# Transformer block with banded attention, pooling branch and gated feed-forward, sequence-sharded

A Trainium2 kernel in raw Bass for eight cores, and a series of changes to it. Each change is traced through the code, then its result is given.

Each of eight cores handles 2048 tokens plus a halo: it normalises and transposes them into feature-major `hT` and `hTh`, runs banded attention and a pooling branch, projects out, and finishes with a gated feed-forward. The Python code records a `Node` for each instruction or group of instructions, with its predecessors in `after`. `schedule` picks an order per engine from a cost model. SBUF buffers and PSUM banks are shared through `Ring` objects: a `Tile` takes a slot at its first use and gives it back once the nodes passed to `free` are done. TensorE does matmuls and transposes into eight PSUM banks, ACT, DVE and Pool do the elementwise work, and data dependencies between engines are named in `after` lists.

## The inputs

The reference program's inputs, by name, type and shape, before any split over the cores:

~~~text
x: float32 [1, 16384, 1024]
g_pre_mix: float32 [1, 1024]
w_in: float32 [1, 1024, 4608]
w_pool_mix: float32 [1, 4, 64, 64]
pool_scale: float32 [1, 256]
w_proj_attn: float32 [1, 256, 1024]
w_proj_pool: float32 [1, 256, 1024]
w_out: float32 [1, 1024, 1024]
g_post_mix: float32 [1, 1024]
g_pre_ffn: float32 [1, 1024]
w_gate_up: float32 [1, 1024, 5632]
w_down: float32 [1, 2816, 1024]
g_post_ffn: float32 [1, 1024]
~~~

## The kernel

This version passes the check below. Parts that the changes do not touch are left out, as marked.

~~~python
import ml_dtypes
import numpy as np
import concourse.bass as bass
import concourse.mybir as mybir
from concourse.bass_utils import run_bass_kernel_spmd
F32 = mybir.dt.float32
BF16 = mybir.dt.bfloat16
AF = mybir.ActivationFunctionType
ALU = mybir.AluOpType
NCORES = 8
S = 16384
D = 1024
T = S // NCORES
NT = T // 128
FF = 2816
NJ = FF // 128
EPS = 1e-6
KB = 1024
LATE = 400
SOON = -200
ARENA_BASE = 18432
ARENA_BYTES = 229376 - ARENA_BASE
class Ring:
    def __init__(self, prog, views, units, fifo=True, follow=()):
        self.prog = prog
        self.fifo = fifo
        self.made = 0
        self.given = 0
        self.views = views
        self.units = units
        self.follow = [n.idx for n in follow]
        self.dsem = [None] * len(views)
        self.dsem_out = [None] * len(views)
    def new(self):
        return Tile(self)
class Unit:
    def __init__(self):
        self.owner = None
        self.free_at = 0.0
        self.old = []
class Tile:
    def __init__(self, ring):
        self.ring = ring
        self.seq = ring.made
        ring.made += 1
        self.slot = None
        self.last = []
        self.left = 0
        self.pre = ()
        self.tok = None
        ring.prog.tiles.append(self)
    def free(self, *toks):
        for n in toks:
            if n not in self.last:
                self.last.append(n)
                self.left += 1
                n.gives.append(self)
    @property
    def ap(self):
        return View(self, lambda v: v)
    def __getitem__(self, k):
        return View(self, lambda v: v[k])
class View:
    def __init__(self, tile, fn):
        self.tile = tile
        self.fn = fn
    def resolve(self, slot=None):
        return self.fn(self.tile.ring.views[self.tile.slot if slot is None else slot])
    def __getitem__(self, k):
        return View(self.tile, lambda v, f=self.fn: f(v)[k])
    def fap(self, dims):
        return View(self.tile, lambda v, f=self.fn: fap(f(v), dims))
    def rearrange(self, *a, **k):
        return View(self.tile, lambda v, f=self.fn: f(v).rearrange(*a, **k))
    def bitcast(self, *a):
        return View(self.tile, lambda v, f=self.fn: f(v).bitcast(*a))
class Node:
    __slots__ = ("idx", "eng", "items", "after", "succ", "cost", "prio", "dma", "sem", "tiles", "gives", "dst", "start", "finish", "tick", "nin", "ready", "table", "port")
class Proc:
    def __init__(self, idx, sem):
        self.idx = idx
        self.sem = sem
        self.count = 0
        self.snaps = {}
        self.prior = None
def fap(ap, dims):
    if isinstance(ap, View):
        return ap.fap(dims)
    return bass.AP(tensor=ap.tensor, offset=ap.offset, ap=[ap.ap[0]] + [tuple(d) for d in dims])
class Eng:
    def __init__(self, prog, name):
        self.prog = prog
        self.name = name
        self.proc = prog.new_proc("p_" + name)
        self.ops = []
        self.meta = []
        self.seen = {}
        self.free = 0.0
        self.ready = []
        self.table = None
        self.open = None
    def group(self, after=()):
        return Group(self, after)
    def call(self, method, *args, after=(), **kw):
        n = self.open
        if n is None:
            n = self.prog.node(self)
        aps = [a for a in args if isinstance(a, (bass.AP, View))]
        aps = [kw[k] for k in ("out",) if k in kw] + aps + [a for k, a in kw.items() if k != "out" and isinstance(a, (bass.AP, View))]
        n.items.append((method, args, kw))
        n.after.update(a.idx for a in after if a is not None)
        self.prog.place_of(n, aps)
        n.cost += op_cost(self.name, method, aps, kw)
        n.port |= self.name == "vector" and sum(not in_psum(a) and nelem(peek(a)) > 1 for a in aps[1:]) > 1
        if method == "activation" and TABLES.get(kw["func"]):
            n.table = TABLES[kw["func"]]
        return n
    def dma(self, out, in_, sem=None, after=(), ahead=150):
        n = self.prog.node(self)
        n.items.append(("dma_start", (), dict(out=out, in_=in_)))
        n.after.update(a.idx for a in after if a is not None)
        self.prog.place_of(n, [out, in_])
        o, i = peek(out), peek(in_)
        n.dma = max(nbytes(o), nbytes(i))
        n.cost = 0.55 if self.name == "gpsimd" else 0.06
        n.dst = out if isinstance(out, View) else in_
        n.sem = sem
        n.prio -= ahead
        if sem is not None:
            if sem.prior is not None:
                n.after.add(sem.prior)
            sem.prior = n.idx
        return n
    def __getattr__(self, method):
        if method.startswith("_"):
            raise AttributeError(method)
        return lambda *a, **k: self.call(method, *a, **k)
class Group:
    def __init__(self, eng, after):
        self.eng = eng
        self.after = after
    def __enter__(self):
        n = self.eng.open = self.eng.prog.node(self.eng)
        n.after.update(a.idx for a in self.after if a is not None)
        return n
    def __exit__(self, *a):
        self.eng.open = None
def peek(a):
    return a.resolve(0) if isinstance(a, View) else a
def in_psum(a):
    return type(peek(a).tensor).__name__.startswith("PSum")
def nelem(ap):
    n = 1
    for _, c in list(ap.ap)[1:]:
        n *= int(c)
    return n
def nbytes(ap):
    return nelem(ap) * int(list(ap.ap)[0][1]) * (2 if ap.dtype == BF16 else 4)
def unit_step(ap):
    d = [x for x in list(ap.ap)[1:] if int(x[1]) > 1]
    return not d or int(d[-1][0]) in (0, 1)
TABLES = {AF.Exp: ("exp", "ln"), AF.Tanh: ("exp",), AF.Ln: ("ln",), AF.Silu: ("silu",), AF.Sqrt: ("sqrt",)}
def op_cost(eng, method, aps, kw):
    n = nelem(peek(aps[0]))
    if eng == "tensor":
        if method == "transpose":
            return 0.09
        rows = int(list(peek(aps[1]).ap)[0][1])
        return max(n * (0.00024 if rows <= 32 else 0.000422), 0.03)
    strided = not all(unit_step(peek(a)) for a in aps)
    if eng == "scalar":
        n = max(n, nelem(peek(aps[1])))
        return 0.19 + 0.00086 * n
    if eng == "vector":
        if method == "reciprocal" or kw.get("op") == ALU.divide:
            return 0.1 + 0.00645 * n
        if all(peek(a).dtype == BF16 and not in_psum(a) for a in aps):
            return 0.12 + 0.00060 * n
        return 0.12 + (0.00170 if strided else 0.00110) * n
    return 0.17 + (0.0040 if strided else 0.0021) * n
class Prog:
    def __init__(self, nc):
        self.nc = nc
        self.procs = []
        self._ctx = []
        self.nodes = []
        self.tiles = []
        self.nsb = 0
        self.bias = 0
        self.pe = Eng(self, "tensor")
        self.act = Eng(self, "scalar")
        self.dve = Eng(self, "vector")
        self.pool = Eng(self, "gpsimd")
        self.sp = Eng(self, "sync")
        self.engs = [self.pe, self.act, self.dve, self.pool, self.sp]
    def new_proc(self, name):
        cm = self.nc.semaphore(name)
        h = cm.__enter__()
        self._ctx.append(cm)
        p = Proc(len(self.procs), h)
        self.procs.append(p)
        return p
    def sb(self, name, shape, dtype, off):
        esz = 2 if dtype == BF16 else 4
        n = 1
        for s_ in shape[1:]:
            n *= s_
        assert off % 32 == 0, (name, off)
        assert off + n * esz <= ARENA_BYTES, (name, off, n * esz, ARENA_BYTES)
        self.nsb += 1
        return self.nc.alloc_sbuf_tensor_at("%s_%d" % (name, self.nsb), list(shape), dtype, offset=ARENA_BASE + off)
    def ring(self, name, shape, dtype, offs, fifo=True, follow=()):
        full = tuple(slice(None) for _ in shape)
        return Ring(self, [self.sb("%s%d" % (name, i), shape, dtype, o)[full] for i, o in enumerate(offs)], [Unit() for _ in offs], fifo, follow)
    def node(self, eng):
        n = Node()
        n.idx = len(self.nodes)
        n.eng = eng
        n.items, n.tiles, n.gives = [], [], []
        n.after, n.succ = set(), []
        n.cost, n.dma, n.sem, n.table, n.dst = 0.0, 0, None, None, None
        n.prio = n.idx + self.bias
        n.port = False
        self.nodes.append(n)
        return n
    def place_of(self, n, aps):
        for x in aps:
            if isinstance(x, View) and x.tile not in n.tiles:
                n.tiles.append(x.tile)
                n.after.update(x.tile.ring.follow)
    LAT = 0.1
    SELF = 0.06
    DMA_RATE = 0.26e6
    DMA_HEAD = 1.4
    DMA_TAIL = 1.6
    TOL = 0.12
    LOOK = 48
    BACKLOG = 6.0
    def place(self, vt):
        best = None
        if vt.ring.fifo and vt.seq != vt.ring.given:
            return None
        for i, u in enumerate(vt.ring.units):
            us = u if isinstance(u, tuple) else (u,)
            if any(x.owner is not None for x in us):
                continue
            t = max(x.free_at for x in us)
            if best is None or t < best[0] - 1e-9:
                best = (t, i)
        return best
    def earliest(self, n):
        t = n.ready
        if n.port:
            t = max(t, self.pool.free)
        elif n.eng is self.pool and not n.dma:
            t = max(t, self.port_free)
        if n.dma:
            t = max(t, self.dma_free - self.BACKLOG)
        for vt in n.tiles:
            if vt.slot is None:
                p = self.place(vt)
                if p is None:
                    return None
                if p[0] > t:
                    t = p[0]
        return t
    def fill(self, until):
        e, (ring, make) = self.pe, self.filler
        vt = ring.new()
        p = self.place(vt)
        start = max(e.free, p[0]) if p else until
        count = int((until - start - 0.35) / 0.216)
        if count < 2:
            return
        n = self.node(e)
        make(n, vt, count)
        vt.slot, vt.last = p[1], [n]
        n.tiles, n.nin = [vt], 0
        units = ring.units[vt.slot]
        vt.pre = [m for x in units for m in x.old]
        n.start = start
        e.free = start + n.cost
        n.finish = e.free + 0.12
        for x in units:
            x.free_at, x.old = n.finish + self.LAT, [n]
        self.order.append(n)
    def schedule(self):
        nodes = self.nodes
        for n in nodes:
            n.nin = len(n.after)
            n.ready = 0.0
            for d in n.after:
                nodes[d].succ.append(n.idx)
        for n in nodes:
            if n.nin == 0:
                n.eng.ready.append(n)
        for e in self.engs:
            e.ready.sort(key=lambda n: n.prio)
        self.dma_free = 0.0
        self.port_free = 0.0
        self.order = []
        import bisect
        left = len(nodes)
        while left:
            pick = None
            for e in self.engs:
                best = None
                look = self.LOOK
                for n in e.ready:
                    t = self.earliest(n)
                    if t is None:
# ... lines 312 to 315 left out
                    if t <= e.free + self.TOL:
                        best = (max(t, e.free), n)
                        break
                    if best is None or t < best[0] - 1e-9:
                        best = (t, n)
                if best is not None and (pick is None or best[0] < pick[0] - 1e-9):
                    pick = best
            if pick is None:
# ... lines 324 to 327 left out
            if e is self.pe and e.free > 0.0 and t > e.free + 1.0:
                self.fill(t)
                t = max(t, e.free)
            left -= 1
            e.ready.remove(n)
# ... lines 333 to 342 left out
            n.start = t
            cost = n.cost
            if n.table is not None and e.table not in n.table:
                cost += 1.3
                e.table = n.table[0]
            e.free = t + cost
# ... lines 349 to 374 left out
    def dma_sem(self, n):
        if n.sem is not None:
            return n.sem
        tile = n.dst.tile
        sems = tile.ring.dsem if n.items[0][2]["out"] is n.dst else tile.ring.dsem_out
        if sems[tile.slot] is None:
            sems[tile.slot] = self.new_proc("r%d" % len(self.procs))
        return sems[tile.slot]
# ... lines 383 to 426 left out
    def finish(self, last):
        e, need = self.sp, {}
        for n in last:
            need[n.tick[0]] = max(need.get(n.tick[0], 0), n.tick[1])
        for p, v in need.items():
            if e.seen.get(p, 0) < v:
                e.meta.append(("wait", p, v))
                e.ops.append(lambda q, s=self.procs[p].sem, v=v: q.wait_ge(s, v))
# ... lines 435 to 463 left out
                def body(q, e=e):
                    for f in e.ops:
                        f(q)
# ... lines 467 to 469 left out
def build_program():
    nc = bass.Bass("TRN2", target_bir_lowering=False)
    def din(name, shape, dt=F32):
        return nc.dram_tensor(name, list(shape), dt, kind="ExternalInput").ap()
# ... lines 474 to 492 left out
    out_d = nc.dram_tensor("out", [T, D], F32, kind="ExternalOutput").ap()
    x1s_d = nc.dram_tensor("x1s", [T, D], F32, kind="Internal").ap()
    P = Prog(nc)
    pe, act, dve, pool, sp = P.pe, P.act, P.dve, P.pool, P.sp
    pscm = nc.psum_tensor("ps", [128, 8, 512], F32)
    ps = pscm.__enter__()
    bank = [Unit() for _ in range(8)]
    def singles(ids):
        return Ring(P, [ps[:, b, :] for b in ids], [(bank[b],) for b in ids], False)
    def pairs(ids, fifo=False):
        return Ring(P, [ps[:, b:b + 2, :] for b in ids], [(bank[b], bank[b + 1]) for b in ids], fifo)
# ... lines 504 to 507 left out
    def take(nbytes):
        nonlocal o
        r = o
        o += (nbytes + 63) // 64 * 64
        return r
# ... lines 513 to 523 left out
    R_HT = take(32 * KB)
# ... lines 525 to 554 left out
    UX = R2 + 36 * KB
    UL = 528
# ... lines 557 to 564 left out
    def x_load(i):
        src, ring = (xo, xst) if i < NT else (xh, xsth)
        j = i % NT
        t = ring.new()
        t.tok = sp.dma(t[:, :], src[j * 128:(j + 1) * 128, :])
        sp_x.append(t.tok)
        return t
    tab_order = [4, 5, 6, 7, 0, 1, 2, 3, 4, 5, 6, 7]
    tab_t = []
    def tab(n):
        while len(tab_t) < min(n + 2, len(tab_order)):
            t = tabs.new()
            t.tok = sp.dma(t[:, :, :], tab_d[tab_order[len(tab_t)]], ahead=250, after=sp_x[-1:])
            tab_t.append(t)
        return tab_t[n]
    d_wq2, d_wk2 = [], []
    xt = [x_load(0)]
    d_small = act.dma(small[:, :], small_d[:, :], dsem("d_small"))
    d_ident = act.dma(ident[:, :], ident_d[:, :], dsem("d_ident"))
    xt += [x_load(i) for i in range(1, 4)]
    for c in range(2):
# ... lines 586 to 592 left out
    m_warm = dve.memset(warm_t[:, :], 1.0)
    act.activation(out=warm_t[:, 1:2], in_=warm_t[:, 0:1], func=AF.Sqrt, after=[m_warm])
    m_half = dve.memset(nhalf[:, :], -0.5)
    v_gains = dve.tensor_scalar(out=gains[:, :], in0=small[:, 0:16], scalar1=32.0, scalar2=None, op0=ALU.mult, after=[d_small])
    v_psc = dve.tensor_scalar(out=psc[:, :], in0=small[:, 16:18], scalar1=0.5, scalar2=None, op0=ALU.mult, after=[d_small])
    m_mix = dve.memset(wmixb[:, :, :], 0.0)
    m_v2 = dve.memset(v2[:, :, :, 1:5:3, :], 2.0)
    def warm(n, vt, count):
        n.after.add(d_ident.idx)
        n.cost = 0.216 * count
        for _ in range(count):
            n.items.append(("matmul", (vt[:, :], ident[:, :], fap(ident[:, :], [(0, 4), (1, 128)])), dict(start=True, stop=True)))
    P.filler = (any1, warm)
    def rstd(src, junk_ring, after, by_dve=False, by_pool=False):
        s_, j = st.new(), junk_ring.new()
        if by_dve:
            sq = dve.scalar_tensor_tensor(out=j[:, :], in0=src, scalar=1.0, in1=src, op0=ALU.mult, op1=ALU.mult, accum_out=s_[:, 0:1], after=after)
        else:
            sq = act.activation(out=j[:, :], in_=src, func=AF.Square, accum_out=s_[:, 0:1], after=after)
        j.free(sq)
        if by_pool:
            e = pool.tensor_scalar(out=s_[:, 0:1], in0=s_[:, 0:1], scalar1=D * EPS, scalar2=None, op0=ALU.add, after=[sq])
            s_.tok = pool.tensor_tensor(out=s_[:, 1:2], in0=s_[:, 0:1], in1=nhalf[:, :], op=ALU.pow, after=[e, m_half])
        else:
            e = act.activation(out=s_[:, 0:1], in_=s_[:, 0:1], func=AF.Sqrt, scale=1.0, bias=D * EPS, after=[sq])
            s_.tok = dve.reciprocal(out=s_[:, 1:2], in_=s_[:, 0:1], after=[e])
        return s_, sq
    def to_feature_major(src, rs, ring, xb, gain, dst, after, war):
        cp = act.activation(out=xb[:, :], in_=src, func=AF.Copy, scale=rs[:, 1:2], after=[rs.tok] + after)
        rs.free(cp)
        b = ring.new()
        psb = b.ap.bitcast(BF16).rearrange("p (k t) -> p k t", k=8)
        with pe.group([cp, d_ident]) as tr:
            for k in range(8):
                pe.transpose(out=psb[:, k, :], in_=xb[:, k * 128:(k + 1) * 128], identity=ident[:, :])
        xb.free(tr)
        h = dve.tensor_tensor(out=dst, in0=psb, in1=gain.unsqueeze(2).to_broadcast([128, 8, 128]), op=ALU.mult, after=[tr, v_gains] + war)
        b.free(h)
        return cp, h
    def mm8(out, lhs, rhs, nk=8, after=(), claim=()):
        with pe.group(after) as n:
            for t in claim:
                n.tiles.append(t)
                n.after.update(t.ring.follow)
            for k in range(nk):
                pe.matmul(out, lhs(k), rhs(k), start=(k == 0), stop=(k == nk - 1))
        return n
    def rope(ring, wa, wb, rhs, tn, dst_a, dst_b, view, after, war=(), n=512, t0=0):
        tb = tab(tn)
        b = ring.new()
        cos, sin = tb[:, 0, t0:t0 + n], tb[:, 1, t0:t0 + n]
        ma = mm8(b[:, 0, 0:n], wa, rhs, after=after)
        mb = mm8(b[:, 1, 0:n], wb, rhs, after=after)
        done = []
        for dst, fa, fb, op in ((dst_a, cos, sin, ALU.subtract), (dst_b, sin, cos, ALU.add)):
            t = rt.new()
            va = dve.tensor_tensor(out=t[:, 0, 0:n], in0=b[:, 0, 0:n], in1=fa, op=ALU.mult, after=[ma, tb.tok])
            vb = dve.tensor_tensor(out=t[:, 1, 0:n], in0=b[:, 1, 0:n], in1=fb, op=ALU.mult, after=[mb, tb.tok])
            w = pool.tensor_tensor(out=dst, in0=view(t[:, 0, 0:n]), in1=view(t[:, 1, 0:n]), op=op, after=[va, vb] + list(war))
            t.free(w)
            b.free(va, vb)
            tb.free(va, vb)
            done.append(w)
        return [ma, mb], done
    def v_block(ring, wv, tok, dst, after, war=()):
        b = ring.new()
        m = mm8(b[:, 0:256], tok, wv, after=after)
        c = act.activation(out=fap(dst, [(192, 2), (128, 2), (1, 64)]), in_=b[:, 0:256].rearrange("p (g e d) -> p g e d", g=2, e=2), func=AF.Copy, after=[m] + list(war))
        b.free(c)
        return m, c
    v_r = lambda t: t.rearrange("p (a r) -> p r a", r=16)
    v_rho = lambda t: t.rearrange("p (j rho) -> p rho j", rho=4)
    v_col = lambda t: t.rearrange("p (a m rho) -> p rho m a", m=4, rho=4)
    v_id = lambda t: t
    h_ok = [None] * (2 * NT)
    hT_mm = [[] for _ in range(4)]
    hTh_mm, x_cp, xs_tr = [], [], []
    q2_mm, k2_mm, v2_mm = [], [], []
    q2_w, k2_w, v2_w = [], [], []
    def qk2_unit(kind, s, halo):
        w, src = (wq2 if kind == "q" else wk2), (hTh if halo else hT)
        slot = 0 if halo else 1
        if kind == "q":
# ... lines 676 to 678 left out
        h0 = 4 * s + NT * halo
        mm, done = rope(any2, lambda k: w[:, 0, k, :], lambda k: w[:, 1, k, :], lambda k: src[:, k, s * 512:(s + 1) * 512], s + 4 * halo, da, db, v_r,
                        after=h_ok[h0:h0 + 4] + (d_wq2 if kind == "q" else d_wk2))
        (q2_mm if kind == "q" else k2_mm).extend(mm)
        (hTh_mm if halo else hT_mm[s]).extend(mm)
        (q2_w if kind == "q" else k2_w).extend(done)
    def v2_unit(r, halo):
        src = hTh if halo else hT
        m, c = v_block(any1, lambda k: wv2[:, k, :], lambda k: src[:, k, r:2048:16], v2[:, r, 0 if halo else 1, :, :],
                       after=h_ok[NT * halo:NT * halo + NT] + [d_wv2])
        v2_mm.append(m)
        v2_w.append(c)
        for q in ([hTh_mm] if halo else hT_mm):
            q.append(m)
    d_w01 = {}
    for i in range(2 * NT):
        P.bias = SOON
        halo = i >= NT
        t = xt.pop(0)
        rs, sq = rstd(t[:, :], junk, [t.tok], i < 8 and i % 2 == 1)
        j = (i % NT) * 128
        cp, h_ok[i] = to_feature_major(t[:, :], rs, any1, xsb.new(), gpre, (hTh if halo else hT)[:, :, j:j + 128], [],
                                       x_cp[:NT] if halo else [])
        t.free(cp)
        x_cp.append(cp)
        if halo and i + 5 < 2 * NT:
            xt.append(x_load(i + 5))
        P.bias = 0
        if i % 4 == 3:
            s = (i // 4) % 4
            if not halo:
                qk2_unit("q", s, False)
            qk2_unit("k", s, halo)
        if i == NT - 1:
            P.bias = LATE
            for r in range(16):
                v2_unit(r, False)
            P.bias = 0
            todo = [("k%d" % c, wk01[:, c, :, :], wk_d[c]) for c in range(4)] + [("v%d" % g, wv01[:, g, :, :], wv_d[g]) for g in range(2)]
            todo += [("u%d" % c, wu[:, c, :, :], wu_d[c]) for c in range(2)] + [("q%d" % c, wq01[:, c, :, :], wq_d[c]) for c in range(4)]
        if halo and todo and i + 3 < 2 * NT:
# ... lines 720 to 725 left out
    for g in range(4):
        c, hf = g // 2, g % 2
        d_mix.append(pool.dma(wmixb[64 * hf:64 * hf + 64, c, 64 * hf:64 * hf + 64], wmix_d[g, :, :], dsem("d_mix%d" % g), after=[sp_x[-1], m_mix]))
    for r in range(16):
        v2_unit(r, True)
    V01 = R3
    K01 = R3 + 21 * 768
    Q01 = K01 + 12 * KB
    assert Q01 + 8 * KB <= R4
    over_x = x_cp[NT:]
    over_w = x_cp[NT:] + q2_mm + k2_mm + v2_mm
    over_t = v2_mm + [n for n in h_ok[NT:]]
    v01 = P.sb("v01", [128, 21, 6, 64], BF16, V01)
    v0 = Ring(P, [v01[:, i, :, :] for i in range(9)], [Unit() for _ in range(9)], True, over_x)
    v1 = Ring(P, [v01[:, 9 + 4 * i:13 + 4 * i, :, :] for i in range(3)], [Unit() for _ in range(3)], True, over_x)
    k0 = P.ring("k0", [128, 2, 512], BF16, [K01 + i * 4 * KB for i in range(3)], follow=over_w)
    k1 = P.ring("k1", [128, 2, 4, 128], BF16, [K01 + i * 4 * KB + 2 * KB for i in range(3)], follow=over_w)
    q01 = P.ring("q01", [128, 2, 2, 512], BF16, [Q01 + i * 4 * KB for i in range(2)], follow=over_t)
    PT = P.ring("PT", [128, 2, 512], BF16, [R6 + i * 2 * KB for i in range(2)], follow=over_x)
    m_v01 = dve.memset(v01[:, :, 1:5:3, :], 2.0, after=over_x)
    V0, V1, K0, K1, Q = {}, {}, {}, {}, {}
    w01_mm, w01_pool = [], []
    def wtok(kind, *cs):
        return [d_w01[kind + str(c)] for c in cs]
    def f1(s, r1, r2):
        tn = 8 + s
        src, got = (hT, hT_mm[s]) if s >= 0 else (hTh, hTh_mm)
        c0 = 512 * s if s >= 0 else 1536
        h0 = 4 * s if s >= 0 else 2 * NT - 4
        ok = h_ok[h0:h0 + 4]
        rhs = lambda k: src[:, k, c0:c0 + 512]
        col4 = lambda ap: ap.rearrange("p (rho m a) -> p rho m a", rho=4, m=4)
        K0[s], K1[s], V1[s] = k0.new(), k1.new(), v1.new()
        K0[s].tok, K1[s].tok, V1[s].tok = [], [], []
        if s >= 0:
            Q[s] = q01.new()
            Q[s].tok = [[], []]
        for g in range(2):
            if s >= 0:
                mm, done = rope(r2, lambda k: wq01[:, 2 * g, k, :], lambda k: wq01[:, 2 * g + 1, k, :], rhs, tn,
                                col4(Q[s][:, g, 0, :]), col4(Q[s][:, g, 1, :]), v_col, after=ok + wtok("q", 2 * g, 2 * g + 1))
                Q[s].tok[g] = done
                got.extend(mm)
                w01_mm.extend(mm)
                w01_pool.extend(done)
            if g == 0:
                n0 = 0 if s >= 0 else 384
                mm, done = rope(r2, lambda k: wk01[:, 0, k, :], lambda k: wk01[:, 1, k, :], lambda k: src[:, k, c0 + n0:c0 + 512], tn,
                                K0[s][:, 0, n0:512], K0[s][:, 1, n0:512], v_id, after=ok + wtok("k", 0, 1), n=512 - n0, t0=n0)
                K0[s].tok = done
            else:
                mm, done = rope(r2, lambda k: wk01[:, 2, k, :], lambda k: wk01[:, 3, k, :], rhs, tn, K1[s][:, 0, :, :], K1[s][:, 1, :, :], v_rho,
                                after=ok + wtok("k", 2, 3))
                K1[s].tok = done
            got.extend(mm)
            w01_mm.extend(mm)
            w01_pool.extend(done)
            for i in range(4):
                if s < 0 and g == 0 and i < 3:
                    continue
                if g == 0:
                    t = V0[4 * s + i] = v0.new()
                    m, t.tok = v_block(r1, lambda k: wv01[:, 0, k, :], lambda k: src[:, k, c0 + 128 * i:c0 + 128 * i + 128], t[:, :, :], ok + wtok("v", 0), [m_v01])
                else:
                    m, c = v_block(r1, lambda k: wv01[:, 1, k, :], lambda k: src[:, k, c0 + i:c0 + 512:4], V1[s][:, i, :, :], ok + wtok("v", 1), [m_v01])
                    V1[s].tok.append(c)
                got.append(m)
                w01_mm.append(m)
    f1(-1, any1, any2)
    uh_w = []
    for c in range(2):
        b = any1.new()
        m = mm8(b[:, 0:16], lambda k: wu[:, c, k, :], lambda k: hTh[:, k, 2032:2048], after=[h_ok[2 * NT - 1]] + wtok("u", c))
        hTh_mm.append(m)
        uh_w.append(dve.tensor_copy(out=uh[:, c, :], in_=b[:, 0:16], after=[m]))
        b.free(uh_w[c])
    both0 = masks[:, 0, 128:384]
    def att_qk(pair, items, mask, after):
        pt, sb = PT.new(), sc2.new()
        with pe.group(after) as m:
            for kf, qf, c0, n in items:
                for half in range(2):
                    for hh in range(2):
                        h = 2 * pair + hh
                        pe.matmul(sb[:, hh, c0:c0 + n], kf(half, h), qf(half, h), start=(half == 0), stop=(half == 1), skip_group_check=True)
        e = act.activation(out=pt[:, :, :], in_=sb[:, :, :], func=AF.Exp, scale=0.125, after=[m])
        sb.free(e)
        w = 512 if mask is not both0 else 256
        v = lambda t: t.rearrange("p h (i n) -> p h i n", n=w)
        pt.tok = dve.tensor_tensor(out=v(pt[:, :, :]), in0=v(pt[:, :, :]), in1=fap(mask, [(0, 2), (0, 512 // w), (1, w)]), op=ALU.mult, after=[e, d_masks])
        return pt, m
    def v_lhs(vb, h):
        o_ = (0, 1, 3, 4)[h]
        return vb[:, o_:o_ + 2, :]
    def att_pv(pair, ob, pt, items, first, after):
        with pe.group([pt.tok] + after) as m:
            for hh in range(2):
                h = 2 * pair + hh
                for j, (vb, of, c0, n) in enumerate(items):
                    pe.matmul(of(ob[:, hh, :]), v_lhs(vb, h), pt[:, hh, c0:c0 + n], start=(first and j == 0), stop=True, skip_group_check=True)
        pt.free(m)
        return m
    HR = lambda h: slice(32 * h, 32 * h + 32)
# ... lines 829 to 860 left out
        def q0f(i, w):
            return lambda half, h: fap(qs[HR(h), 0, half, 8 * i:512], [(32, 16), (1, 8 * w)])
        def o0f(i, w):
            return lambda bk: fap(bk[:, 8 * i:512], [(32, 16), (1, 8 * w)])
        def q1f(rho):
            return lambda half, h: qs[HR(h), 1, half, 128 * rho:128 * rho + 128]
        def o1f(rho):
            return lambda bk: bk[:, 128 * rho:128 * rho + 128]
        def k0f(kb):
            t, c = (K0[s - 1], 384) if kb == 0 else (K0[s], 128 * kb - 128)
            return lambda half, h: t[HR(h), half, c:c + 128]
        def g0(its):
            return ([(k0f(kb), q0f(i, w), c, n_) for kb, i, w, c, n_ in its],
                    [(V0[4 * s + kb - 1][:, :, :], o0f(i, w), c, n_) for kb, i, w, c, n_ in its],
                    Q[s].tok[0] + K0[s].tok + K0[s - 1].tok, [V0[4 * s + kb - 1].tok for kb, _, _, _, _ in its])
# ... lines 876 to 921 left out
    def pooled(s, r1):
        yp[s], yp_w[s] = ypr.new(), []
        for c in range(2):
            X = uX[c]
# ... lines 926 to 930 left out
            uX_end[c] = act.activation(out=X[:, 16:UL], in_=u[:, :], func=AF.Copy, after=[m, head, uX_add[c]] + g2_pv)
            def shift_add(dst, src, k, after):
                return pool.tensor_tensor(out=dst[:, 2 * k - 1:UL], in0=src[:, 2 * k - 1:UL], in1=src[:, k - 1:UL - k], op=ALU.add, after=after)
            y = uX_add[c] = shift_add(uY, X, 1, [head, uX_end[c]] + uY_z + g2_pv)
# ... lines 935 to 957 left out
    mT_w = {s: [] for s in range(4)}
    def merge(blocks, r1):
        for c in range(8):
            wt = wgs.new()
# ... lines 962 to 1019 left out
    def out_proj(i):
# ... lines 1021 to 1029 left out
        x1 = x1b.new()
        v = dve.scalar_tensor_tensor(out=x1[:, :], in0=y, scalar=rs[:, 1:2], in1=gpost[:, :], op0=ALU.mult, op1=ALU.mult, after=[rs.tok, v_gpost])
        b.free(v)
        rs.free(v)
        w = pool.tensor_tensor(out=x1[:, :], in0=x1[:, :], in1=xi[:, :], op=ALU.add, after=[v, xi.tok])
        xi.free(w)
        x1_ev[i] = sp.dma(x1s_d[r, :], x1[:, :], after=[w])
        rs2, sq2 = rstd(x1[:, :], junkd, [w], by_pool=True)
        cp, h_ok[i] = to_feature_major(x1[:, :], rs2, any1, xs2.new(), gffn, hT[:, :, r], [w], hT_mm[s])
        x1.free(x1_ev[i], sq2, cp)
    wgu_n = []
    gu_mm = {0: [], 1: []}
    ff_w = {0: [], 1: []}
    dn_mm = {0: [], 1: []}
    def gate_up(hf):
        for j in range(NJ):
# ... lines 1046 to 1048 left out
            for b in range(2):
                tok = slice(hf * 1024 + b * 512, hf * 1024 + (b + 1) * 512)
                h0 = hf * 8 + b * 4
                pb = any2.new()
                ma = mm8(pb[:, 0, :], lambda k: w[:, 0, k, :], lambda k: hT[:, k, tok], after=[w.tok] + h_ok[h0:h0 + 4] + last_gate)
                mb = mm8(pb[:, 1, :], lambda k: w[:, 1, k, :], lambda k: hT[:, k, tok], after=[w.tok] + h_ok[h0:h0 + 4] + last_gate)
                w.free(ma, mb)
                t = sa.new()
                e = act.activation(out=t[:, :], in_=pb[:, 0, :], func=AF.Silu, after=[ma] + last_tanh)
                v = dve.tensor_tensor(out=ffT[:, j, b * 512:(b + 1) * 512], in0=pb[:, 1, :], in1=t[:, :], op=ALU.mult,
                                      after=[mb, e] + merged + (dn_mm[0] if hf else []))
                pb.free(e, v)
# ... lines 1061 to 1063 left out
    def down(i):
        il = i % 8
        r = slice(i * 128, (i + 1) * 128)
        xi = xin.new()
        xi.tok = sp.dma(xi[:, :], x1s_d[r, :], after=[x1_ev[i]])
        b = any2.new()
        ms = []
        for h2 in range(2):
            ms.append(mm8(b[:, h2, :], lambda j: ffT[:, j, il * 128:(il + 1) * 128],
                          lambda j: wdn_a[:, j, h2 * 512:(h2 + 1) * 512] if j < 16 else wdn_b[:, j - 16, h2 * 512:(h2 + 1) * 512], nk=NJ, after=ff_w[i // 8] + d_wdn))
        dn_mm[i // 8].extend(ms)
        x1 = x1b.new()
        if i < NT - 1:
            y = b.ap.rearrange("p a b -> p (a b)")
            rs, sq = rstd(y, junkd, ms, by_pool=i < NT // 2)
            g = dve.tensor_tensor(out=x1[:, :], in0=y, in1=gfin[:, :], op=ALU.mult, after=[sq, v_gfin])
            b.free(sq, g)
            w = dve.scalar_tensor_tensor(out=x1[:, :], in0=x1[:, :], scalar=rs[:, 1:2], in1=xi[:, :], op0=ALU.mult, op1=ALU.add, after=[rs.tok, g, xi.tok])
            out_evs.append(sp.dma(out_d[r, :], x1[:, :], after=[w]))
            rs.free(w)
            xi.free(w)
            x1.free(out_evs[-1])
            return
        j, s_ = junkd.new(), [st.new(), st.new()]
        sq, g, w = [], [], []
        for h2 in range(2):
            c = slice(h2 * 512, (h2 + 1) * 512)
            sq.append(act.activation(out=j[:, c], in_=b[:, h2, :], func=AF.Square, accum_out=s_[h2][:, 0:1], after=[ms[h2]]))
            g.append(dve.tensor_tensor(out=x1[:, c], in0=b[:, h2, :], in1=gfin[:, c], op=ALU.mult, after=[sq[h2], v_gfin]))
            if h2 == 0:
                e = dve.tensor_scalar(out=s_[0][:, 1:2], in0=s_[0][:, 0:1], scalar1=D * EPS, scalar2=None, op0=ALU.add, after=[sq[0]])
        b.free(*sq, *g)
        j.free(*sq)
        q = act.activation(out=s_[1][:, 0:1], in_=s_[1][:, 0:1], func=AF.Sqrt, scale=1.0, bias=s_[0][:, 1:2], after=[sq[1], e])
        p = dve.reciprocal(out=s_[1][:, 1:2], in_=s_[1][:, 0:1], after=[q])
        s_[0].free(q)
        for h2 in (1, 0):
            c = slice(h2 * 512, (h2 + 1) * 512)
            w.append(dve.scalar_tensor_tensor(out=x1[:, c], in0=x1[:, c], scalar=s_[1][:, 1:2], in1=xi[:, c], op0=ALU.mult, op1=ALU.add, after=[p, g[h2], xi.tok]))
            out_evs.append(sp.dma(out_d[r, c], x1[:, c], dsem("d_out%d" % h2), after=[w[-1]]))
        s_[1].free(*w)
        xi.free(*w)
        x1.free(*out_evs[-2:])
    for i in range(NT):
        out_proj(i)
    gate_up(0)
    d_wdn = []
    for i in range(11):
        j = 2 * i
        dst = wdn_a[:, j:j + 2, :] if j < 16 else wdn_b[:, j - 16:j - 14, :]
        d_wdn.append(pool.dma(dst, wdn_d[:, j:j + 2, :], dsem("d_wd%d" % i), after=[wgu_n[2 * i]] + (out_mm[i // 2] if j < 16 else sum(out_mm.values(), []))))
    for i in range(8):
        down(i)
# ... lines 1117 to 1122 left out
def _tables():
    half = 32
    inv_freq = 10000.0 ** (-(np.arange(half, dtype=np.float64) * 2.0 / 64.0))
    ang = np.arange(-T, S, dtype=np.float64)[:, None] * inv_freq[None, :]
    i = np.arange(128) % 32
    return np.cos(ang).astype(np.float32)[:, i].T, np.sin(ang).astype(np.float32)[:, i].T
def _masks(halo):
    def col(n):
        rho, m, a = np.meshgrid(np.arange(4), np.arange(4), np.arange(n // 16), indexing="ij")
        return (16 * a + 4 * m + rho).ravel()
# ... lines 1133 to 1136 left out
    def band(k, q):
        d = q[None, :] - k[:, None]
        return ((d >= 0) & (d <= 128)).astype(np.float32)
    prev0, cur0, both0 = band(key - 128, col(128)), band(key, col(128)), band(key, col(256))
    prev1, cur1 = band(key - 128, qs), band(key, qs)
    prev2, cur2 = band(key - 128, ident), band(key, ident)
# ... lines 1143 to 1151 left out
    def chunks(wcols, n):
        nc_ = wcols.shape[1] // n
        return np.ascontiguousarray(wcols.reshape(8, 128, nc_, n).transpose(2, 1, 0, 3))
    def halves(w):
        return w.reshape(D, 3, 4, 2, 32).transpose(0, 1, 3, 2, 4).reshape(D, 768)
# ... lines 1157 to 1172 left out
    def fm(g):
        return np.ascontiguousarray(np.asarray(g, f).reshape(8, 128).T)
# ... lines 1175 to 1200 left out
def kernel(x, g_pre_mix, w_in, w_pool_mix, pool_scale, w_proj_attn, w_proj_pool, w_out,
           g_post_mix, g_pre_ffn, w_gate_up, w_down, g_post_ffn):
    in_maps = _host_inputs(x, g_pre_mix, w_in, w_pool_mix, pool_scale, w_proj_attn, w_proj_pool, w_out,
                           g_post_mix, g_pre_ffn, w_gate_up, w_down, g_post_ffn)
    nc = build_program()
    res = run_bass_kernel_spmd(nc, in_maps, core_ids=list(range(NCORES)))
    out = np.concatenate([np.asarray(r["out"], np.float32) for r in res.results], axis=0)
    return out.reshape(1, S, D)
~~~

## The check

Each version is built for the chip and then run in the instruction-level simulator with its race detector on. The run must end, and the outputs must be finite and agree with the reference within bounds. A version can fail by a data race (a PSUM bank conflict among them), a semaphore race, a deadlock, NaN or inf, wrong values, a read of memory that it has not written, or a refusal by the build. The simulator fills memory that was never written with NaN and refuses most reads of bytes that still belong to an earlier tile.

## Change 1, to the kernel above

~~~diff
--- before.py
+++ after.py
@@ -1076,7 +1076,7 @@
         if i < NT - 1:
             y = b.ap.rearrange("p a b -> p (a b)")
             rs, sq = rstd(y, junkd, ms, by_pool=i < NT // 2)
-            g = dve.tensor_tensor(out=x1[:, :], in0=y, in1=gfin[:, :], op=ALU.mult, after=[sq, v_gfin])
+            g = dve.tensor_tensor(out=x1[:, :], in0=y, in1=gfin[:, :], op=ALU.mult, after=ms + [v_gfin])
             b.free(sq, g)
             w = dve.scalar_tensor_tensor(out=x1[:, :], in0=x1[:, :], scalar=rs[:, 1:2], in1=xi[:, :], op0=ALU.mult, op1=ALU.add, after=[rs.tok, g, xi.tok])
             out_evs.append(sp.dma(out_d[r, :], x1[:, :], after=[w]))
@@ -1089,7 +1089,7 @@
         for h2 in range(2):
             c = slice(h2 * 512, (h2 + 1) * 512)
             sq.append(act.activation(out=j[:, c], in_=b[:, h2, :], func=AF.Square, accum_out=s_[h2][:, 0:1], after=[ms[h2]]))
-            g.append(dve.tensor_tensor(out=x1[:, c], in0=b[:, h2, :], in1=gfin[:, c], op=ALU.mult, after=[sq[h2], v_gfin]))
+            g.append(dve.tensor_tensor(out=x1[:, c], in0=b[:, h2, :], in1=gfin[:, c], op=ALU.mult, after=[ms[h2], v_gfin]))
             if h2 == 0:
                 e = dve.tensor_scalar(out=s_[0][:, 1:2], in0=s_[0][:, 0:1], scalar1=D * EPS, scalar2=None, op0=ALU.add, after=[sq[0]])
         b.free(*sq, *g)
~~~

The change lets the `gfin` multiply in `down` start after the matmuls instead of after the ACT square, for every token tile. Two things are to be checked: whether ACT's square and DVE's multiply may read the same PSUM banks of `b` with no order between them, and whether `b` and `x1` are reused only after both readers and all later users finish.

For `i < NT - 1`, `y` spans both banks of the pair `b`, 128 partitions by 1024 fp32. `rstd` issues the ACT Square over `y` after `ms`. The DVE multiply `g` takes the same `y` as `in0`, and its list is now `ms + [v_gfin]`. For `i < NT // 2` the rest of `rstd` runs on `pool`. There the tile's other DVE node, `w`, waits for the square through `rs.tok`, but it also waits for `g`, so it cannot hold `g` back. The same two matmul groups therefore release both readers. The Trainium skill (PSUM — Partial Sum Buffer) forbids two engines on one bank and quadrant at once, reads included.

Reuse holds: `b.free(sq, g)` names both readers, and `x1.free(out_evs[-1])` names the store that follows `w` and `g`.

The last tile has the same gap between `sq[h2]` and `g[h2]`. It is met later, because `gate_up(1)` rewrites `ffT` only after `dn_mm[0]`. ACT and DVE already race on `b` in the earlier tiles, where a colliding read can return wrong data.

Verdict: it fails with a data race.

Result: the version failed with a data race.

~~~text
PsumBankConflict: PSUM bank conflict (core 0): DVE READ(ps) and the earlier Activation READ(ps) both use PSUM bank 4, partitions 0-31, and nothing orders them: the earlier instruction is Activation instruction #418 and engine DVE is only synchronized with Activation instructions through #416. Two engines may not access one 2048-byte PSUM bank within the same 32-partition quadrant at the same time, reads included and whether or not their bytes overlap (here partitions 0-127 on Activation and 0-127 on DVE): the bank is one single-ported RAM per partition and the hardware does not arbitrate. On trn2 the NEFF runs to completion and NRT reports TRAINIUM_NC_ERROR_TYPE_PSUM_COLLISION (NRT_EXEC_COMPLETED_WITH_ERR, code 1004), a colliding read can return corrupted data and a colliding Activation or DVE write is mostly dropped; measured for every pairing of a PE write, an Activation read or write and a DVE read or write in one block, clean across quadrants and across banks. Order the two with a semaphore wait, or put them on different banks. (neuron-cc's scheduler fences such pairs, in a pass concourse does not run; Tile serializes the accesses to each PSUM bank.)
[cut]
~~~

## Change 2, to the kernel above

~~~diff
--- before.py
+++ after.py
@@ -1089,7 +1089,7 @@
         for h2 in range(2):
             c = slice(h2 * 512, (h2 + 1) * 512)
             sq.append(act.activation(out=j[:, c], in_=b[:, h2, :], func=AF.Square, accum_out=s_[h2][:, 0:1], after=[ms[h2]]))
-            g.append(dve.tensor_tensor(out=x1[:, c], in0=b[:, h2, :], in1=gfin[:, c], op=ALU.mult, after=[sq[h2], v_gfin]))
+            g.append(dve.tensor_tensor(out=x1[:, c], in0=b[:, h2, :], in1=gfin[:, c], op=ALU.mult, after=[ms[h2], v_gfin]))
             if h2 == 0:
                 e = dve.tensor_scalar(out=s_[0][:, 1:2], in0=s_[0][:, 0:1], scalar1=D * EPS, scalar2=None, op0=ALU.add, after=[sq[0]])
         b.free(*sq, *g)
~~~

The change makes the last tile's two `gfin` multiplies in `down` wait for their half's matmuls instead of that half's ACT square. Two things are to be checked: whether `sq[h2]` and `g[h2]` may read the PSUM bank `b[:, h2, :]` with no order between them, and whether the final writes to `x1` still wait, through `p` and `g[h2]`, for everything they read.

In the last tile, `b[:, h2, :]` is 512 fp32 on 128 partitions: one whole 2 KiB bank, all four quadrants. `sq[0]`, an ACT Square, reads half 0 of `b`, one bank, after `ms[0]`. `g[0]`, a DVE multiply, reads the same half and now waits for `[ms[0], v_gfin]`. The DVE node `e` does wait for `sq[0]`, but `g[0]` is recorded before `e`, has the smaller `prio`, and is released by `ms[0]` while `e` still needs the square to finish. So DVE reaches `g[0]` with no wait that covers `sq[0]`. The Trainium skill (PSUM — Partial Sum Buffer) says two engines reading one bank and quadrant together collide, and that the hardware does not arbitrate.

The writes to `x1` hold. Each final `scalar_tensor_tensor` lists `p`, `g[h2]` and `xi.tok`; `p` follows `q`, `q` follows `sq[1]` and `e`, and `e` follows `sq[0]`. Both sums and the multiplied half are complete before use.

What remains is that `sq[h2]` and `g[h2]`, first `sq[0]` and `g[0]`, read one PSUM bank unordered, a data race.

Verdict: it fails with a data race.

Result: the version failed with a data race.

~~~text
PsumBankConflict: PSUM bank conflict (core 0): DVE READ(ps) and the earlier Activation READ(ps) both use PSUM bank 2, partitions 0-31, and nothing orders them: the earlier instruction is Activation instruction #483 and engine DVE is only synchronized with Activation instructions through #482. Two engines may not access one 2048-byte PSUM bank within the same 32-partition quadrant at the same time, reads included and whether or not their bytes overlap (here partitions 0-127 on Activation and 0-127 on DVE): the bank is one single-ported RAM per partition and the hardware does not arbitrate. On trn2 the NEFF runs to completion and NRT reports TRAINIUM_NC_ERROR_TYPE_PSUM_COLLISION (NRT_EXEC_COMPLETED_WITH_ERR, code 1004), a colliding read can return corrupted data and a colliding Activation or DVE write is mostly dropped; measured for every pairing of a PE write, an Activation read or write and a DVE read or write in one block, clean across quadrants and across banks. Order the two with a semaphore wait, or put them on different banks. (neuron-cc's scheduler fences such pairs, in a pass concourse does not run; Tile serializes the accesses to each PSUM bank.)
[cut]
~~~

## Change 3, to the kernel above

~~~diff
--- before.py
+++ after.py
@@ -742,7 +742,8 @@
     k1 = P.ring("k1", [128, 2, 4, 128], BF16, [K01 + i * 4 * KB + 2 * KB for i in range(3)], follow=over_w)
     q01 = P.ring("q01", [128, 2, 2, 512], BF16, [Q01 + i * 4 * KB for i in range(2)], follow=over_t)
     PT = P.ring("PT", [128, 2, 512], BF16, [R6 + i * 2 * KB for i in range(2)], follow=over_x)
-    m_v01 = dve.memset(v01[:, :, 1:5:3, :], 2.0, after=over_x)
+    vones = P.sb("vones", [128, 21, 6, 64], BF16, V01)
+    m_v01 = dve.memset(vones[:, :, 1:5:3, :], 2.0, after=over_x)
     V0, V1, K0, K1, Q = {}, {}, {}, {}, {}
     w01_mm, w01_pool = [], []
     def wtok(kind, *cs):
@@ -1076,7 +1077,7 @@
         if i < NT - 1:
             y = b.ap.rearrange("p a b -> p (a b)")
             rs, sq = rstd(y, junkd, ms, by_pool=i < NT // 2)
-            g = dve.tensor_tensor(out=x1[:, :], in0=y, in1=gfin[:, :], op=ALU.mult, after=[sq, v_gfin])
+            g = dve.tensor_tensor(out=x1[:, :], in0=y, in1=gfin[:, :], op=ALU.mult, after=ms + [v_gfin])
             b.free(sq, g)
             w = dve.scalar_tensor_tensor(out=x1[:, :], in0=x1[:, :], scalar=rs[:, 1:2], in1=xi[:, :], op0=ALU.mult, op1=ALU.add, after=[rs.tok, g, xi.tok])
             out_evs.append(sp.dma(out_d[r, :], x1[:, :], after=[w]))
@@ -1089,7 +1090,7 @@
         for h2 in range(2):
             c = slice(h2 * 512, (h2 + 1) * 512)
             sq.append(act.activation(out=j[:, c], in_=b[:, h2, :], func=AF.Square, accum_out=s_[h2][:, 0:1], after=[ms[h2]]))
-            g.append(dve.tensor_tensor(out=x1[:, c], in0=b[:, h2, :], in1=gfin[:, c], op=ALU.mult, after=[sq[h2], v_gfin]))
+            g.append(dve.tensor_tensor(out=x1[:, c], in0=b[:, h2, :], in1=gfin[:, c], op=ALU.mult, after=[ms[h2], v_gfin]))
             if h2 == 0:
                 e = dve.tensor_scalar(out=s_[0][:, 1:2], in0=s_[0][:, 0:1], scalar1=D * EPS, scalar2=None, op0=ALU.add, after=[sq[0]])
         b.free(*sq, *g)
~~~

The change writes the 2.0 columns through `vones`, a second tensor at the address of `v01`, and lets the `gfin` multiplies in `down` wait for matmuls instead of squares. Two things are to be checked: whether `att_pv` may read through `v01`, as written and ordered, bytes that `m_v01` stored through `vones`, and whether ACT and DVE may read `b` in PSUM unordered.

`v01` and `vones` are two tensors of 21 × 768 bytes at the same offset `V01`. `m_v01` now stores blocks 1 and 4 of each row (`1:5:3`) under the name `vones`. `v_block` stores through `v01` at element offsets 0, 128, 192 and 320, which are blocks 0, 2, 3 and 5. `v_lhs` starts at block 0, 1, 3 or 4 and takes two, so every head reads block 1 or block 4 through `v01`. The order is sound: `c` waits for `m_v01`, and `g0` lists `V0[4 * s + kb - 1].tok`. A chip would find 2.0 there. The simulator, however, refuses bytes that still belong to another tensor, and these belong to `vones`.

In `down`, the ACT squares and the `gfin` multiplies both read `b` after the same matmuls with no edge between them, a PSUM bank race. It is met second: `down` multiplies `ffT`, built by `gate_up` from the `hT` that `out_proj` rewrites downstream of attention. The run already stops at `att_pv`'s read of `v01`.

Verdict: it reads memory that it has not written, or goes out of bounds.

Result: the version read memory that it had not written, or went out of bounds.

~~~text
RuntimeError: Attempt to read data for sbuf tensor v01_73_115 (id: 78) accessed memory that's potentially conflicting with
  - vones_84_126 (line 211, 
~~~
